# A change to a kernel

A Trainium2 kernel in raw Bass. Each change is traced through the code before it is run; then its result is given, and at the end why.

## The inputs

From the reference program:

~~~python
D_MODEL = 1024
BATCH = 1
SEQ = 256
DEPTH = 1
DEC_BATCH = 8
DEC_SEQ = 8
PAST_LEN = 2048
PAGE_SIZE = 128
SSD_D_INNER = D_MODEL
SSD_HEADDIM = 64
SSD_HEADS = SSD_D_INNER // SSD_HEADDIM
SSD_GROUPS = 2
SSD_STATE = 128
SSD_CONV = 4
SSD_CHUNK = 128
SSD_CONV_DIM = SSD_D_INNER + 2 * SSD_GROUPS * SSD_STATE
S5_WIDTH = D_MODEL
S5_GROUP = 16
S5_GROUPS = S5_WIDTH // S5_GROUP
S5_STATE = 64
IN_PROJ_SPLITS = (
    SSD_D_INNER,
    SSD_D_INNER + SSD_CONV_DIM,
    SSD_D_INNER + SSD_CONV_DIM + SSD_HEADS,
    SSD_D_INNER + SSD_CONV_DIM + SSD_HEADS + S5_WIDTH,
    SSD_D_INNER + SSD_CONV_DIM + SSD_HEADS + S5_WIDTH + D_MODEL,
)
IN_PROJ_DIM = SSD_D_INNER + SSD_CONV_DIM + SSD_HEADS + S5_WIDTH + 2 * D_MODEL
MEM_LEN = 256
MEM_HEADS = 4
MEM_HEAD_DIM = D_MODEL // MEM_HEADS
MOE_GROUPS = 4
MOE_EXPERTS_PER_GROUP = 8
MOE_TOP_K = 2
MOE_D_FF = D_MODEL // 2
NORM_EPS = 1e-6
kernel_name = 'hybrid_ssd_s5_memxattn_hmoe_step'
~~~

The reference program's inputs, by name, type and shape:

~~~text
x_prompt: float32 [1, 256, 1024]
x_sample: float32 [8, 8, 1024]
state_conv: float32 [1, 8, 3, 1536]
state_ssd: float32 [1, 8, 16, 64, 128]
state_s5_re: float32 [1, 8, 64, 64]
state_s5_im: float32 [1, 8, 64, 64]
cache_mem_k: float32 [1, 8, 256, 4, 256]
cache_mem_v: float32 [1, 8, 256, 4, 256]
mem_prompt: float32 [1, 256, 1024]
norm_mix_g: float32 [1, 1024]
w_in: float32 [1, 1024, 5648]
conv_w: float32 [1, 4, 1536]
conv_b: float32 [1, 1536]
ssd_dt_bias: float32 [1, 16]
ssd_a_log: float32 [1, 16]
ssd_d: float32 [1, 16]
ssd_norm_g: float32 [1, 1024]
w_ssd_branch: float32 [1, 1024, 1024]
s5_lambda_re: float32 [1, 64, 64]
s5_lambda_im: float32 [1, 64, 64]
s5_log_step: float32 [1, 64]
s5_b_re: float32 [1, 64, 64, 16]
s5_b_im: float32 [1, 64, 64, 16]
s5_c_re: float32 [1, 64, 16, 64]
s5_c_im: float32 [1, 64, 16, 64]
s5_d: float32 [1, 1024]
w_glu: float32 [1, 1024, 2048]
b_glu: float32 [1, 2048]
w_mix_out: float32 [1, 1024, 1024]
norm_mem_q_g: float32 [1, 1024]
norm_mem_kv_g: float32 [1, 1024]
w_mem_q: float32 [1, 1024, 1024]
w_mem_k: float32 [1, 1024, 1024]
w_mem_v: float32 [1, 1024, 1024]
w_mem_o: float32 [1, 1024, 1024]
norm_ffn_g: float32 [1, 1024]
w_router_group: float32 [1, 1024, 4]
b_router_group: float32 [1, 4]
w_router_expert: float32 [1, 1024, 32]
b_router_expert: float32 [1, 32]
w_exp_gate: float32 [1, 4, 8, 1024, 512]
w_exp_up: float32 [1, 4, 8, 1024, 512]
w_exp_down: float32 [1, 4, 8, 512, 1024]
norm_final_g: float32 [1024]
~~~

## The kernel

This version passes the check below. Parts that the changes do not touch are left out, as marked.

~~~python
from contextlib import ExitStack
import concourse.bass as bass
from concourse import mybir
F32 = mybir.dt.float32
F32R = mybir.dt.float32r
I32 = mybir.dt.int32
ACT = mybir.ActivationFunctionType
ALU = mybir.AluOpType
AX = mybir.AxisListType
P = 128
D = 1024
KT = D // P
NP, NS = 256, 64
T = NP + NS
NB, LS = 8, 8
# ... lines 16 to 18 left out
CT = CD // P
# ... lines 20 to 77 left out
RING = 6
STAT_SLOTS = 2
SPLIT_AT = 3 * 4096
Q = LS
NCK = T // Q
PCK = NP // Q
# ... lines 84 to 114 left out
LATE = {5: ["dtT"], 7: ["dt3"], 9: ["cs"]}
def plan():
    j = ["par"]
    j += [f"x{k}" for k in range(5)] + ["rx", "x5", "u50"]
    j += [f"u5{m}" for m in range(1, 6)]
    j += [f"m{c}{h}" for c in range(2) for h in range(2)]
    j += [f"u5{m}" for m in range(6, KT)]
    j += ["s5h", "cvs"]
    j += [f"ct{q}" for q in range(4)]
    j += STAGE
    for m in range(CT):
        j += [f"xbc{m}"] + LATE.get(m, [])
    j += ["ye0", "yo0", "ye1", "yo1", "kk0"]
    for ft in range(KT):
        j += [f"fy{ft}", f"ty{ft}"]
        if ft + 2 < KT:
            j += [f"ye{ft + 2}", f"yo{ft + 2}"]
        if ft == 0:
            j.append("kk1")
    j += ["ko00", "ko01", "ko10", "ko11"]
    j += ["z0", "s5o0", "s5o1", "z1"] + [f"nc{q}" for q in range(3)]
    j += ["cumT"]
    j.append("z2")
    j += [f"ecs{q}" for q in range(4)]
    for c in range(NC):
        j += [f"tr{c}0", f"tr{c}1", f"tb{c}", f"cb{c}"]
    j += [f"cs{hd}" for hd in range(4)]
    j += ["s00", "s01", "h00a", "h00b"]
    for t in range(KT):
        if t + 2 < KT:
            j += [f"cs{2 * t + 4}", f"cs{2 * t + 5}"]
# ... lines 146 to 152 stand in the diff
    j += [f"sb{m}" for m in range(KT)] + [f"gb{m}" for m in range(4, KT)]
    for h in range(2):
        j += [f"gv{m}" for m in range(4 * h, 4 * h + 4)] + [f"gg{m}" for m in range(4 * h, 4 * h + 4)]
    for u in range(4):
        j += [f"mx{u}{c}" for c in range(NC - (u == 3))]
        if u:
            j += [f"fq{2 * u - 2}", f"fq{2 * u - 1}"]
    j += [f"mx3{NC - 1}", "q0", "fq6", "fq7", "q1", "rsb"] + [f"q{m}" for m in range(2, KT)]
    j += ["sc0"] + [f"kt0{i}" for i in range(4)]
    for k in range(NB):
        if k < NB - 1:
            j.append(f"sc{k + 1}")
        j.append(f"pt{k}")
        if k:
            j.append(f"ot{k - 1}")
        j.append(f"sp{k}")
        if k < NB - 1:
            j += [f"kt{k + 1}{i}" for i in range(4)]
        j.append(f"ao{k}")
    j.append(f"ot{NB - 1}")
    for u in range(4):
        j += [f"o{u}{c}" for c in range(NC - (u == 3))]
        if u:
            j += [f"ft{2 * u - 2}", f"ft{2 * u - 1}"]
    j += [f"o3{NC - 1}", "ft6", "ft7", "lg", "rk"]
    return j
PLAN = plan()
RB = 6
BANK = {job: (n % RB, n // RB) for n, job in enumerate(PLAN)}
assert len(BANK) == len(PLAN)
LAST = {f"{kind}{i}": f"{kind}{4 * i + 3}" for kind, n in (("u5", 2), ("xbc", 3), ("mk", 2)) for i in range(n)}
LAST.update({f"mv{i}": f"mv{2 * i + 1}" for i in range(2)})
SEMS = (
# ... lines 186 to 188 left out
    "zs dtx sp_e dt_ready cs_in wdec etot bblk zf ze csm mt y_done ysq yr yn glu_used "
    "whi wlo hn_hi hn_lo yb_hi yb_lo u5_hi u5_lo mrg_hi mrg_lo q_hi q_lo ao_hi ao_lo diag rsb ssq rsn tn wrg nmax prn nmax_s pexp_s sb_full ob_full osb zeroed lgT rt_lg nm rt_a rt_e rt_m rt_d rt_x window npass "
    "raw_rest unit_done half_done hg rsf fys sil hid sel selw side4 side5 side6 side7 got4 got5 got6 got7 y_a y_b pass_done fy "
        "out_kv out_s5 out_st0 out_st1 out_st2 out_st3 out_hl ss_fin out_y out_y0"
).split()
def layer(nc, a, o):
    ctx = ExitStack()
    with ctx:
# ... lines 197 to 201 left out
        ring = sb("ring", [P, RING * 4096])
        work_at = (nc.sbuf_base + 31) // 32 * 32
        work = sb("work", [P, 23820])
# ... lines 205 to 208 left out
        slots = [ring[:, 4096 * i:4096 * (i + 1)] for i in range(RING)]
# ... lines 210 to 215 left out
        def r(at, *dims):
# ... lines 217 to 220 left out
            return view(ring[:, at:at + n], dims)
# ... lines 222 to 230 left out
        before = sb("before", [P, P])
        upto_s = sb("upto_s", [NS, NB, LS])
        same_s = sb("same_s", [NS, NB, LS])
# ... lines 234 to 279 left out
        def bank(job):
            return psum[BANK[job][0]]
        def got(eng, job):
            b, turn = BANK[job]
            eng.wait_ge(full[b], turn + 1)
        def done(eng, job):
            b, turn = BANK[job]
            eng.wait_ge(free[b], turn + 1)
        def emptied(ins, job):
            ins.then_inc(free[BANK[job][0]], 1)
# ... lines 290 to 312 left out
        xcT = w(9216, CT, T)
        mnT = w(13056, KT, MEM)
        cmat = [ring[:, 8192 + 4608 * i:12800 + 4608 * i] for i in range(2)]
        btab = [view(v[:, 0:4096], (HST, 2, Q, S5K)) for v in cmat]
        ctab = [view(v, (HST, 2, Q + 1, S5K)) for v in cmat]
        bT = view(ring[:, 17408:21504], (HST, 2, P))
        cnat = view(ring[:, 17408:19456], (2, KT, 2, S5N))
        sin = view(ring[:, 21504:24064], (2, NST, NCK))
        memraw = view(ring[:, 21504:23552], (2, D))
        yT = [view(ring[:, 21504 + 1024 * i:22528 + 1024 * i], (Q, 4, 2, S5K)) for i in range(2)]
        sls = view(ring[:, 24064:24576], (2, NB * NST))
        kbd = [view(ring[:, 17408:21504], (4, Q, P)), w(13056, 4, Q, P)]
        bx = w(15104, 2, NST, 2, S5K)
        btmp = w(15104, HST, Q, S5K)
        cn = w(17152, 2, NST, S5K)
        ug = w(18176, 8, KT * NCK)
        bnat = w(20736, 2, NST, S5K)
        bb = w(21760, 2, NST, S5K)
        hprev = w(20736, 2, NST, NCK)
        h0s = w(23296, 2, NB, NST)
        rot = w(9216, 2, NST, PCK)
        rottmp = w(11264, 2, NST, 16)
        rm = w(12032, NST, PCK)
        slt = w(11520, NB, NST)
        ctmp = [view(cmat[1][:, 0:2304], (HST, Q + 1, S5K)), w(9216, HST, Q + 1, S5K)]
        m1 = [view(v[:, 0:1024], (2, HST, PCK)) for v in cmat]
        m2 = [view(v[:, 1024:2048], (2, HST, PCK)) for v in cmat]
        cvin = [w(18176 + 347 * i, 347) for i in range(2)]
        cvout = [w(18870 + 344 * i, 344) for i in range(2)]
        scr = nc.dram_tensor("u5_scratch", (P, Q * KT * NCK), F32, kind="Internal").ap()
        kout = w(13056, 2, D)
        s5out = w(15104, 6, P)
        ncout = w(16128, CD)
        xdt = r(0, NC, D)
        wx = r(3072, NC, D)
        bblk = r(6144, 2, NB, P)
# ... lines 349 to 354 stand in the diff
        ecs = w(17664, KT, 192)
        btok = w(19200, NC, 2, P)
        cbT = w(19968, 2, T)
        dm = [w(20736 + T * i, T) for i in range(8)]
        cumT = w(23500, T)
        ytmp = w(23300, 192)
        dsm = of_early(12, NC, HEADS)
        dtx, dte, dtl, dtm, dt_, dtA, csk, tot, wend, etot = (dsm[:, i] for i in range(10))
        anegb = dsm[:, 10, 0]
        dtS = w(19584, T)
        zT = view(ring[:, 8192:8192 + KT * T], (KT, T))
        ysq = w(9216, KT, T)
        yv, yr0, yr1, rb = (w(21376 + 320 * i, T) for i in range(4))
        mrg = w(15616, KT, T)
        thB = [w(at, T) for at in (20736, 21056, 22656, 22976)] + [w(9216 + T * m, T) for m in range(4, KT)]
        val = w(11776, 4, T)
        th = [w(18176 + 320 * i, T) for i in range(2)]
        h = w(20736, NC, D)
        uhi = [usplit[:, 2 * CH * i:2 * CH * i + CH].rearrange("p (k n) -> p k n", k=KT) for i in range(2)]
        ulo = [usplit[:, 2 * CH * i + CH:2 * CH * (i + 1)].rearrange("p (k n) -> p k n", k=KT) for i in range(2)]
        def op(at):
            return view(ops[at][:, :], (KT, T))
        hn_hi, hn_lo = op(18176), op(0)
        yb_hi, yb_lo = op(9216), op(13056)
        u5_hi, u5_lo = (view(ops[at][:, :], (Q, KT, NCK)) for at in (13056, 2560))
        mrg_hi, mrg_lo = op(0), op(15616)
        q_hi, q_lo = op(18176), op(13056)
        ao_hi, ao_lo = op(0), op(15360)
        rsb = w(9216, T)
        diag = w(9536, NC, P)
        qT = w(2560, KT, T)
        kv = [view(slots[5], (2, 2, D)), view(ring[:, 8192:12288], (2, 2, D)), w(9216, 2, 2, D)]
# ... lines 387 to 407 left out
        raw = ([work[:, at:at + CH] for at in (9216, 11264)] + [ring[:, at:at + CH] for at in (20480, 22528)]
               + [work[:, 13312:13312 + CH]]
               + [ring[:, at:at + CH] for at in (8192, 10240, 4096, 6144, 0, 2048, 12288, 14336, 16384, 18432)]
# ... lines 411 to 432 left out
        def _(sp):
            sp.dma_start(xt[:, 0:2, :], a["x_prompt"][0].rearrange("(c p) d -> p c d", p=P)).then_inc(s["ld_x"], 16)
            sp.dma_start(xt[0:NS, 2, :], a["x_sample"].rearrange("b l d -> (b l) d")).then_inc(s["ld_x"], 16)
# ... lines 436 to 493 left out
            for t in range(KT):
                if t == 2:
                    sp.wait_ge(s["out_s5"], 128)
# ... lines 497 to 502 left out
            for n in range(BIDX["ga1"], len(BLOCKS)):
                load_block(n)
                if BLOCKS[n][0] == "mx0":
                    sp.wait_ge(s["glu_used"], 4)
                    sp.dma_start(h[:, 0:2, :], a["x_prompt"][0].rearrange("(c p) d -> p c d", p=P)).then_inc(s["ld_h"], 16)
                    sp.dma_start(h[0:NS, 2, :], a["x_sample"].rearrange("b l d -> (b l) d")).then_inc(s["ld_h"], 16)
# ... lines 509 to 576 left out
            sp.dma_start(o["yp"][0, P:NP, 0:BLK], fy[1][:, 0:BLK]).then_inc(s["out_y0"], 16)
        @block.gpsimd
        def _(pool):
            n = [0]
            def q(ins):
                n[0] += 1
                ins.then_inc(s["pool"], 1)
                pool.wait_ge(s["pool"], n[0])
# ... lines 585 to 589 left out
            for v, c in ((upto_s, 1.0), (same_s, 1.0), (sel16, 1.0), (dsm, 0.0)):
# ... lines 591 to 597 left out
            keep(upto_s[:, :, :], [[LS, NB], [1, LS]], 0, -1, 0.0)
            keep(upto_s[:, :, :], [[-LS, NB], [0, LS]], 0, 1, 0.0)
            keep(same_s[:, :, :], [[-LS, NB], [0, LS]], 0, 1, 0.0)
            keep(same_s[:, :, :], [[LS, NB], [0, LS]], LS - 1, -1, 0.0)
# ... lines 602 to 615 left out
            for k in range(1, 5):
                m = 2 ** k
                new, old = rot[:, :, :, m:2 * m], rot[:, :, :, 0:m]
                er = e[:, 3 + k, 0].unsqueeze(1).unsqueeze(3).to_broadcast([P, 2, NST, m])
                ei = e[:, 3 + k, 1].unsqueeze(1).unsqueeze(3).to_broadcast([P, 2, NST, m])
# ... lines 621 to 624 left out
            q(pool.tensor_copy(rm, s5p[:, 0].unsqueeze(2).to_broadcast([P, NST, PCK])))
# ... lines 626 to 628 left out
            pool.tensor_tensor(wr[:, :, :], wr[:, :, :], vec[:, V_FFN:V_FFN + KT].unsqueeze(2).to_broadcast([P, KT, NG + NG * NE]),
# ... lines 630 to 632 left out
            l8 = [lpow[:, ri, 0].unsqueeze(1).to_broadcast([P, NB, NST]) for ri in range(2)]
# ... lines 634 to 643 left out
            pool.dma_start(o["mv"][0, 0].rearrange("(c p) a d -> p c (a d)", p=P), vm).then_inc(s["out_kv"], 16)
            done(pool, "ko11")
            pool.dma_start(o["mk"][0, 0].rearrange("(c p) a d -> p c (a d)", p=P), kout).then_inc(s["out_kv"], 16)
            done(pool, "s5o1")
            done(pool, "s5o0")
            for ri, part in enumerate(("re", "im")):
                pool.dma_start(o[part + "p"].rearrange("l b (s h) n -> (l b s) (h n)", h=2),
                               s5out[0:NST, ri]).then_inc(s["out_s5"], 16)
                for k in range(2):
                    pool.dma_start(o[part + "s"].rearrange("l b (s h) n -> (l b s) (h n)", h=2)[P * k:P * (k + 1)],
                                   s5out[:, 2 + 2 * ri + k]).then_inc(s["out_s5"], 16)
            done(pool, "nc2")
            done(pool, "nc1")
            pool.dma_start(o["cvp"].rearrange("l b t n -> (l b t) n"), ncout[0:3]).then_inc(s["out_s5"], 16)
            pool.dma_start(o["cvs"].rearrange("l b t n -> (l b t) n"), ncout[3:27]).then_inc(s["out_s5"], 16)
            for t in range(KT):
                done(pool, f"ns{t}b")
# ... lines 661 to 664 left out
            for name, v in (("out_kv", 32), ("out_s5", 128), ("out_hl", 16), ("out_st0", 32),
# ... lines 666 to 668 left out
        def _(act):
            n = [0]
            def q(ins):
                n[0] += 1
                ins.then_inc(s["act"], 1)
                act.wait_ge(s["act"], n[0])
# ... lines 675 to 753 left out
            def conv_in(m):
# ... lines 755 to 759 left out
                act.activation(dst[:, 3:3 + NP], bank(job)[:, 0:NP], ACT.Copy)
                emptied(act.activation(dst[:, 259:347].rearrange("p (b l) -> p b l", b=NB)[:, :, 3:11],
                                       bank(job)[:, NP:T].rearrange("p (b l) -> p b l", b=NB), ACT.Copy), job)
            def conv_silu(m):
                act.wait_ge(s["convout"], m + 1)
                v = cvout[m % 2]
                act.activation(xcT[:, m, 0:NP], v[:, 0:NP], ACT.Silu)
                src = v[:, 256:344].rearrange("p (b l) -> p b l", b=NB)[:, :, 3:11]
                act.activation(xcT[:, m, NP:T].rearrange("p (b l) -> p b l", b=NB), src, ACT.Silu).then_inc(s["xc"], 1)
# ... lines 769 to 802 left out
            for m in range(2):
                for hf in range(2):
                    job = f"ko{m}{hf}"
                    got(act, job)
                    emptied(act.activation(kout[:, m, 512 * hf:512 * hf + 512], bank(job)[:, :], ACT.Copy), job)
# ... lines 808 to 822 left out
            act.activation(wend, dtl, ACT.Exp).then_inc(s["wdec"], 1)
            act.activation(etot, tot, ACT.Exp).then_inc(s["etot"], 1)
            keep_z(2)
            for i in range(4):
                got(act, f"ecs{i}")
                emptied(act.activation(ecs[:, 2 * i:2 * i + 2], bank(f"ecs{i}")[:, 0:384].rearrange("p (t l) -> p t l", t=2),
                                       ACT.Exp), f"ecs{i}")
            for c in range(NC):
                R = ROWS[c]
                got(act, f"tb{c}")
                emptied(act.activation(btok[0:R, c].rearrange("p g n -> p (g n)"), bank(f"tb{c}")[0:R, 0:256], ACT.Copy), f"tb{c}")
            def decay(t):
                for hd in (2 * t, 2 * t + 1):
                    job, v = f"cs{hd}", dm[hd % 8]
                    got(act, job)
                    if hd >= 8:
                        got(act, f"yi{(hd - 8) // 2}")
                    for c in range(NC):
                        cols = slice(P * c, P * c + ROWS[c])
                        ins = act.activation(v[:, cols], bank(job)[:, cols], ACT.Relu, scale=-1.0, bias=csk[:, c, hd:hd + 1])
                    emptied(ins, job)
                for hd in (2 * t, 2 * t + 1):
                    done(act, f"cs{hd}")
                    act.activation(dm[hd % 8], dm[hd % 8], ACT.Exp, scale=-1.0).then_inc(s["csm"], 1)
            def rest_z(m):
                act.wait_ge(s["zf"], m - 2)
                act.activation(zT[:, m], psum[6 + (m - 3) % 2][:, 0:T], ACT.Copy).then_inc(s["ze"], 1)
            decay(0)
            decay(1)
            rest_z(3)
            for g in range(2):
                got(act, f"s0{g}")
# ... lines 855 to 867 stand in the diff
                if u < UNITS:
                    n = SPLIT0 + u // 2
                    act.wait_ge(w_in_sem[n % STAT_SLOTS], loads(n))
                    if u >= 2:
                        got(act, UNIT_LAST[u - 2])
                    act.activation(uhi[u % 2], unit_raw(u), ACT.Copy).then_inc(s["whi"], 1)
            got(act, "yi7")
# ... lines 875 to 881 stand in the diff
            rest_z(7)
            act.wait_ge(s["out_st1"], 32)
            for i in range(2):
                got(act, f"hl{i}")
                emptied(act.activation(hlo[:, 4 * i:4 * i + 4].rearrange("p t n -> p (t n)"), bank(f"hl{i}")[:, :],
                                       ACT.Copy), f"hl{i}")
            act.wait_ge(s["ze"], 5)
            act.activation(zT[:, :], zT[:, :], ACT.Silu).then_inc(s["zs"], 1)
            for m in range(KT):
                act.wait_ge(s["y_done"], m + 1)
                act.activation(ysq[:, m], y[:, m], ACT.Square).then_inc(s["ysq"], 1)
            act.wait_ge(s["out_st2"], 32)
            act.wait_ge(s["out_st3"], 32)
            for m in range(KT):
                if m % 2 == 0 and m:
                    split_unit(unit_of("ga0") + m // 2 + 1)
                if m == 4:
                    got(act, "ss4")
                    emptied(act.activation(yr1, bank("ss4")[:, 0:T], ACT.Copy), "ss4")
                if m == 5:
                    done(act, "ssy")
                    act.activation(yr0, yv, ACT.Sqrt).then_inc(s["yr"], 1)
                if m == 6:
                    for k in range(KT):
                        act.wait_ge(s["yn"], k + 1)
                        act.activation(yb_hi[:, k], y[:, k], ACT.Copy).then_inc(s["yb_hi"], 1)
                got(act, f"ga{m}")
                emptied(act.activation(mrg[:, m], bank(f"ga{m}")[:, 0:T], ACT.Tanh, scale=0.5), f"ga{m}")
            def gate_b(m):
                got(act, f"gb{m}")
                emptied(act.activation(thB[m], bank(f"gb{m}")[:, 0:T], ACT.Tanh, scale=0.5), f"gb{m}")
# ... lines 913 to 1000 left out
            for k in range(NB):
# ... lines 1002 to 1013 left out
                else:
# ... lines 1015 to 1018 left out
                    attended(P, NP)
            done(act, f"ot{NB - 1}")
            attended(NP, T)
# ... lines 1022 to 1109 left out
            for i in range(2):
                ins = act.activation(fy[NC - 1][0:NS, BLK * i:BLK * (i + 1)], hg[i][0:NS], ACT.Copy, scale=rs[0:NS, NC - 1:NC])
            ins.then_inc(s["fys"], 1)
            act.wait_ge(s["fys"], 1)
            act.dma_start(o["ys"].rearrange("b l d -> (b l) d"), fy[NC - 1][0:NS]).then_inc(s["out_y"], 16)
            act.wait_ge(s["fy"], 4)
            act.dma_start(o["yp"][0, P:NP, BLK:D], fy[1][:, BLK:D]).then_inc(s["out_y"], 16)
        @block.tensor
        def _(pe):
            at = [0]
            def take(job):
                assert PLAN[at[0]] == job, (PLAN[at[0]], job)
                at[0] += 1
                b, turn = BANK[job]
                if turn:
                    pe.wait_ge(free[b], turn)
                return psum[b]
            def end(ins, job):
                ins.then_inc(full[BANK[job][0]], 1)
            def tr(out, in_, rows=P):
                return nc.tensor.transpose(out, in_, ident[0:rows, 0:rows])
# ... lines 1131 to 1152 left out
            def rows_of_x(b, k):
                for c in range(NC):
                    ins = tr(b[:, P * c:P * c + ROWS[c]], xt[0:ROWS[c], c, P * k:P * (k + 1)], ROWS[c])
                return ins
            pe.wait_ge(s["ld_x"], 32)
            for k in range(5):
                end(rows_of_x(take(f"x{k}"), k), f"x{k}")
                if k == 2:
                    pe.wait_ge(s["ld_vec"], 16 * 9)
                    tr(par[:, 0:124], vecrow[0:124], 124)
                    pe.wait_ge(s["rows"], 1)
                    for i in range(3):
                        tr(par[:, 124 + NST * i:124 + NST * (i + 1)], lamrow[0:NST, i], NST)
                    end(tr(par[:, 220:228], ddrow[0:KT], KT), "par")
# ... lines 1167 to 1175 left out
            def memory_in(c):
                pe.wait_ge(s["xn"], c + 3)
                for hf in range(2):
                    b = take(f"m{c}{hf}")
                    for j in range(4):
                        ins = tr(b[:, P * j:P * (j + 1)], xn[c][:, P * (4 * hf + j):P * (4 * hf + j + 1)])
                    end(ins, f"m{c}{hf}")
# ... lines 1183 to 1198 left out
            for ri in range(2):
                for k in range(2):
                    ins = tr(b[:, 256 * ri + P * k:256 * ri + P * (k + 1)], st_nat[:, ri, k])
            end(ins, "s5h")
            b = take("cvs")
            for k in range(CT):
                ins = tr(b[:, 24 * k:24 * k + 24], cv_nat[0:24, P * k:P * (k + 1)], 24)
            end(ins, "cvs")
            for i in range(4):
                b = take(f"ct{i}")
                for k in range(2):
                    for ri in range(2):
                        ins = tr(b[:, P * (2 * k + ri):P * (2 * k + ri + 1)],
# ... lines 1212 to 1230 left out
            for job in STAGE:
# ... lines 1232 to 1238 left out
                elif kind == "bt":
                    b = take(job)
                    pe.wait_ge(s["btab"], m // 8 + 1)
                    for k in range(2):
                        for ri in range(2):
                            st = 2 * m + k
                            ins = tr(b[:, P * (2 * k + ri):P * (2 * k + ri + 1)],
# ... lines 1246 to 1250 left out
            al = [ones[:, :], ones[:, :], same_s[:, :, :].rearrange("p b l -> p (b l)")]
            for m in range(CT):
                proj("xbc", m, hnT, T)
                if m == 5:
                    b = take("dtT")
                    pe.wait_ge(s["ld_small"], 16 * 8)
                    for k in range(KT):
                        r0 = 32 * (k % 4)
                        ins = nc.tensor.matmul(b[r0:r0 + 32, 0:T], wdt[:, k], hnT[:, k], start=(k < 4), stop=(k >= 4))
# ... lines 1260 to 1299 left out
            def chunk_sum(ft):
# ... lines 1301 to 1310 left out
                for i in range(Q):
                    ins = tr(b[:, NCK * i:NCK * (i + 1)], yT[ft % 2][0:NCK, Q - 1 - i].rearrange("p s h k -> p (s h k)"), NCK)
# ... lines 1313 to 1322 left out
            for m in range(2):
                for hf in range(2):
                    b = take(f"ko{m}{hf}")
                    for j in range(4):
                        ins = tr(b[:, P * j:P * (j + 1)], kT[:, 4 * hf + j, P * m:P * (m + 1)])
                    end(ins, f"ko{m}{hf}")
            proj("z", 0, hnT, T)
            b = take("s5o0")
            for ri in range(2):
                ins = tr(b[0:NST, P * ri:P * (ri + 1)], slp[:, ri])
# ... lines 1333 to 1335 left out
            for ri in range(2):
                for k in range(2):
                    ins = tr(b[:, P * (2 * ri + k):P * (2 * ri + k + 1)], sls[:, ri, P * k:P * (k + 1)])
# ... lines 1339 to 1341 left out
            for i in range(3):
                b = take(f"nc{i}")
                for j in range(4):
                    ins = tr(b[0:27, P * j:P * (j + 1)], last3[:, 4 * i + j])
# ... lines 1346 to 1356 left out
            bs = [take(f"ecs{i}") for i in range(4)]
            for k in range(2):
                for i in range(4):
# ... lines 1360 to 1364 left out
                    if k:
                        end(ins, f"ecs{i}")
# ... lines 1367 to 1378 left out
            for c in range(NC):
                R, c0 = ROWS[c], P * c
                for i in range(2):
                    b = take(f"tr{c}{i}")
                    for j in range(4):
                        ins = tr(b[0:R, P * j:P * (j + 1)], xcT[:, 4 * i + j, c0:c0 + R])
                    end(ins, f"tr{c}{i}")
                b = take(f"tb{c}")
                for g in range(2):
                    ins = tr(b[0:R, P * g:P * (g + 1)], xcT[:, 8 + g, c0:c0 + R])
                end(ins, f"tb{c}")
                b = take(f"cb{c}")
                for g in range(2):
                    ins = nc.tensor.matmul(b[0:R, P * g:P * g + R], xcT[:, 8 + g, c0:c0 + R], xcT[:, 10 + g, c0:c0 + R],
# ... lines 1393 to 1395 left out
            def decays(t):
                bs = [take(f"cs{hd}") for hd in (2 * t, 2 * t + 1)]
                for b, hd in zip(bs, (2 * t, 2 * t + 1)):
                    r0 = 32 * (hd % 4)
                    end(nc.tensor.matmul(b[:, 0:T], ident[r0:r0 + 32, r0 + 16 + hd:r0 + 17 + hd].to_broadcast([32, P]),
                                         cumT[r0:r0 + 32], start=True, stop=True), f"cs{hd}")
            decays(0)
            decays(1)
            rest_z(6, KT)
            done(pe, "tr21")
            done(pe, "tb2")
            for g in range(2):
                b = take(f"s0{g}")
                end(nc.tensor.matmul(b[:, :], btok[:, 0, g], wx[:, 0, 512 * g:512 * g + 512], start=True, stop=True), f"s0{g}")
            def old_states(t):
                pe.wait_ge(s[f"ld_st{t % 4}"], 16 * (t // 4 + 1))
                for hf, k in (("a", 0), ("b", 4)):
                    b = take(f"h0{t}{hf}")
                    for j in range(4):
                        ins = tr(b[:, P * j:P * (j + 1)], hbuf[t % 4][:, k + j])
                    end(ins, f"h0{t}{hf}")
            old_states(0)
            for i in range(4):
                g = i // 2
                for t in (2 * i, 2 * i + 1):
                    if t + 2 < KT:
                        decays(t + 2)
                    b = take(f"yi{t}")
                    pe.wait_ge(s["mt"], 2 * t + 2)
                    for c in range(NC):
                        R = ROWS[c]
                        for q_ in range(2):
                            hd = 2 * t + q_
                            ins = nc.tensor.matmul(b[64 * q_:64 * q_ + 64, P * c:P * c + R], xdt[0:R, c, HD * hd:HD * (hd + 1)],
                                                   dm[hd % 8][0:R, P * c:P * c + R], start=True, stop=True)
                    end(ins, f"yi{t}")
                    rest_z(KT + 3 * t, KT + 3 * t + 1)
# ... lines 1433 to 1452 stand in the diff
            rest_z(4 * KT, 5 * KT)
            done(pe, "s11")
            for i in range(2):
                b = take(f"hl{i}")
                for j in range(4):
                    ins = tr(b[:, P * j:P * (j + 1)], hl[:, P * (4 * i + j):P * (4 * i + j + 1)])
                end(ins, f"hl{i}")
            def proj_split(kind, m, hi_, lo_, ready=None):
                job, u = f"{kind}{m}", unit_of(f"{kind}{m // 4}", m % 4 // 2)
                b = take(job)
                pe.wait_ge(s["wlo"], u + 1)
                for k in range(KT):
                    if ready:
                        pe.wait_ge(s[ready], k + 1)
                    wh, wl = (v[u % 2][:, k, P * (m % 2):P * (m % 2 + 1)] for v in (uhi, ulo))
                    nc.tensor.matmul(b[:, 0:T], wh, hi_[:, k], start=(k == 0), stop=False)
                    nc.tensor.matmul(b[:, 0:T], wh, lo_[:, k], start=False, stop=False)
                    ins = nc.tensor.matmul(b[:, 0:T], wl, hi_[:, k], start=False, stop=(k == KT - 1))
                end(ins, job)
            def tok_part(kind, i, c, hi_, lo_, b, k0, k1):
                R, u = ROWS[c], unit_of(f"{kind}0") + i
                pe.wait_ge(s["wlo"], u + 1)
                for k in range(k0, k1):
                    th_, tl_ = (v[:, k, P * c:P * c + R] for v in (hi_, lo_))
                    nc.tensor.matmul(b[0:R, 0:256], th_, uhi[u % 2][:, k], start=(k == 0), stop=False)
                    nc.tensor.matmul(b[0:R, 0:256], th_, ulo[u % 2][:, k], start=False, stop=False)
                    ins = nc.tensor.matmul(b[0:R, 0:256], tl_, uhi[u % 2][:, k], start=False, stop=(k == KT - 1))
                return ins
            def tok_split(kind, i, c, hi_, lo_):
                job = f"{kind}{i}{c}"
                end(tok_part(kind, i, c, hi_, lo_, take(job), 0, KT), job)
            for m in range(KT):
                if m == 4:
                    b = take("ss4")
                    pe.wait_ge(s["ysq"], KT)
                    for k in range(KT):
                        r0 = 32 * (k % 4)
                        ins = nc.tensor.matmul(b[r0:r0 + 32, 0:T], ones[:, 0:32], ysq[:, k], start=(k < 4), stop=(k >= 4))
# ... lines 1491 to 1508 left out
            def rows_in(k):
                b = take(f"fq{k}")
                for c in range(NC):
                    done(pe, f"mx{k // 2}{c}")
                    ins = tr(b[:, P * c:P * c + ROWS[c]], h[0:ROWS[c], c, P * k:P * (k + 1)], ROWS[c])
# ... lines 1514 to 1555 left out
            def keys(bb):
                K = kv[bb % 3][:, 0]
                pe.wait_ge(s[f"ld_k{bb % 3}"], 16 * (bb // 3 + 1))
                for i in range(4):
                    b = take(f"kt{bb}{i}")
                    for k in range(2):
                        for m in range(2):
                            ft = 2 * i + k
                            ins = tr(b[:, 256 * k + P * m:256 * k + P * (m + 1)], K[:, m, P * ft:P * (ft + 1)])
# ... lines 1565 to 1575 left out
            def sample_scores(bb):
# ... lines 1577 to 1580 left out
                cols = slice(NP + LS * bb, NP + LS * (bb + 1))
                for hd in range(MH):
                    for k in range(2):
                        ins = nc.tensor.matmul(psum[6][32 * hd:32 * hd + LS, 0:MEM], qT[:, 2 * hd + k, cols],
                                               kbT[bb % 2][:, 2 * hd + k], start=(k == 0), stop=(k == 1))
                ins.then_inc(s["sb_full"], 1)
            def sample_out(bb):
                b = take(f"ot{bb}")
                pe.wait_ge(s["osb"], bb + 1)
                for k in range(2):
                    ins = tr(b[:, P * k:P * (k + 1)], oS[:, P * k:P * (k + 1)])
# ... lines 1592 to 1596 left out
            for k in range(NB):
# ... lines 1598 to 1602 left out
                for i in range(2):
                    ins = tr(b[:, P * i:P * (i + 1)], pr[k % 2][:, P * i:P * (i + 1)])
# ... lines 1605 to 1609 left out
                for i in range(2):
                    ins = tr(b[:, P * i:P * (i + 1)], spr[k % 2][:, P * i:P * (i + 1)])
# ... lines 1612 to 1626 left out
                for h_ in range(MH):
                    for i in range(2):
                        ins = nc.tensor.matmul(psum[7][32 * h_:32 * h_ + LS, 0:MD], spT[k % 2][:, i, 32 * h_:32 * h_ + LS],
# ... lines 1630 to 1634 left out
            def features(k):
                b = take(f"ft{k}")
                for c in range(NC):
                    done(pe, f"o{k // 2}{c}")
                    ins = tr(b[:, P * c:P * c + ROWS[c]], h[0:ROWS[c], c, P * k:P * (k + 1)], ROWS[c])
                end(ins, f"ft{k}")
            def logits(k):
# ... lines 1642 to 1644 left out
                r0 = 64 * (k % 2)
                ins = nc.tensor.matmul(psum[6][r0:r0 + NG + NG * NE, 0:T], wr[:, k], tT[k], start=(k < 2), stop=(k >= KT - 2))
# ... lines 1647 to 1699 left out
            with pe.Fori(0, npass) as rr:
# ... lines 1701 to 1774 left out
                def weights_in(i):
                    b = side(f"W{i}")
                    pe.wait_ge(s["selw"], rr * NQ + (i + 1))
                    for c in range(NC):
                        R = ROWS[c]
                        ins = tr(b[:, P * c:P * c + R], selw[0:R, c].rearrange("p x n -> p (x n)"), R)
                    full_(ins, f"W{i}")
                def turn(i):
                    b = side(f"T{i}")
                    pe.wait_ge(s["hid"], rr * NQ + (i + 1))
                    for j in range(4):
                        ins = tr(b[:, P * j:P * (j + 1)], hh[:, j])
# ... lines 1787 to 1816 left out
        def _(dve):
            n = [0]
            def q(ins):
                n[0] += 1
                ins.then_inc(s["dve"], 1)
                dve.wait_ge(s["dve"], n[0])
# ... lines 1823 to 1840 left out
            dve.tensor_copy(lamrow[0:NST, 2].rearrange("p (h n) -> p h n", h=2), lsrow[0:NST].unsqueeze(2).to_broadcast([NST, 2, 64]))
            dve.tensor_copy(ddrow[0:KT].rearrange("p (h n) -> p h n", h=2),
                            dd8[0:KT].unsqueeze(2).to_broadcast([KT, 2, 64])).then_inc(s["rows"], 1)
            dve.wait_ge(s["ld_x"], 32)
            q(TT(junk2[0:NS], xt[0:NS, 2], xt[0:NS, 2], ALU.mult))
            q(dve.tensor_reduce(ss[0:NS, 2:3], junk2[0:NS], AX.X, ALU.add))
# ... lines 1847 to 1887 left out
            def turned(kind, c, R, dst, v0):
                for hf in range(2):
                    job = f"{kind}{c}{hf}"
                    got(dve, job)
                    emptied(TT(dst[:, 4 * hf:4 * hf + 4, P * c:P * c + R],
                               bank(job)[:, :].rearrange("p (k l) -> p k l", k=4)[:, :, 0:R],
                               vec[:, v0 + 4 * hf:v0 + 4 * hf + 4].unsqueeze(2).to_broadcast([P, 4, R]), ALU.mult), job)
# ... lines 1895 to 1926 left out
            crb, cib = (v.unsqueeze(2).to_broadcast([P, NST, S5K]) for v in (cr, ci))
# ... lines 1928 to 1939 left out
            for m in (1, 2, 4):
                new, old = lpow[:, :, Q - 2 * m:Q - m], lpow[:, :, Q - m:Q]
                pr_, pi_ = (lpow[:, ri, Q - m].unsqueeze(1).unsqueeze(2).to_broadcast([P, 2, m, NST]) for ri in range(2))
# ... lines 1943 to 1946 left out
            def step_in(i):
                sts, out = slice(HST * i, HST * (i + 1)), btab[i]
                pw = [lpow[:, ri, 1:Q + 1, sts].rearrange("p j s -> p s j").unsqueeze(3).to_broadcast([P, HST, Q, S5K])
                      for ri in range(2)]
                bv = [bb[:, ri, sts].unsqueeze(2).to_broadcast([P, HST, Q, S5K]) for ri in range(2)]
# ... lines 1952 to 1999 left out
            def step_out(i):
                sts, out, tmp = slice(HST * i, HST * (i + 1)), ctab[i], ctmp[i]
                pw = [lpow[:, ri, :, sts].rearrange("p j s -> p s j").unsqueeze(3).to_broadcast([P, HST, Q + 1, S5K])
                      for ri in range(2)]
                cv = [cn[:, ri, sts].unsqueeze(2).to_broadcast([P, HST, Q + 1, S5K]) for ri in range(2)]
# ... lines 2005 to 2024 left out
            for m in range(CT):
                conv(m)
                if m == 7:
                    got(dve, "dt3")
                    dve.wait_ge(s["ld_small"], 16 * 8)
                    TT(dtx[:, 0:2], bank("dt3")[:, 0:32].rearrange("p (c n) -> p c n", c=2),
                       dtb[:, :].unsqueeze(1).to_broadcast([P, 2, HEADS]), ALU.add)
                    emptied(TT(dtx[0:NS, 2], bank("dt3")[0:NS, 32:48], dtb[0:NS, :], ALU.add), "dt3")
# ... lines 2033 to 2035 left out
                if m == 8:
# ... lines 2037 to 2040 left out
                    STT(out=dtA, in0=dt_, scalar=-1.0, in1=anegb.unsqueeze(1).to_broadcast([P, NC, HEADS]),
                        op0=ALU.mult, op1=ALU.mult).then_inc(s["dt_ready"], 1)
                if m == 10:
                    got(dve, "cs")
                    for dst, c0 in ((csk, 0), (tot, 48)):
                        dve.tensor_copy(dst[:, 0:2], bank("cs")[:, c0:c0 + 32].rearrange("p (c n) -> p c n", c=2))
                        ins = dve.tensor_copy(dst[0:NS, 2], bank("cs")[0:NS, c0 + 32:c0 + 48])
# ... lines 2048 to 2050 left out
            def block_taps(ft):
# ... lines 2052 to 2057 left out
                ins = TT(out, tap.unsqueeze(2).to_broadcast([P, Q, 8, S5K]),
                         mask.unsqueeze(1).unsqueeze(3).to_broadcast([P, Q, 8, S5K]), ALU.mult)
# ... lines 2060 to 2062 left out
                else:
                    q(ins)
                own = kbd[ft // 4][:, ft % 4, Q - 1]
                STT(out=own, in0=ident[:, :], scalar=vec[:, V_D5 + ft:V_D5 + ft + 1], in1=own, op0=ALU.mult, op1=ALU.add)\
                    .then_inc(s["kbd"], 1)
            def chunk_outputs(ft):
                done(dve, f"fy{ft}")
                got(dve, f"ty{ft}")
                v = u5T[:, :, ft]
                emptied(TT(v, v, bank(f"ty{ft}")[:, 0:T].rearrange("p (j c) -> p j c", j=Q), ALU.add), f"ty{ft}")
            for ft in range(6):
                block_taps(ft)
            for ft in range(KT):
                chunk_outputs(ft)
                if ft + 6 < KT:
                    block_taps(ft + 6)
            dve.wait_ge(s["wdec"], 1)
            q(TT(wend, wend, dt_, ALU.mult))
            for c in range(NC):
                R = ROWS[c]
                for i in range(2):
                    job = f"tr{c}{i}"
                    got(dve, job)
                    src = bank(job)[0:R, :].rearrange("p (n d) -> p n d", n=8)
                    cols, hs = slice(512 * i, 512 * i + 512), slice(8 * i, 8 * i + 8)
                    TT(xdt[0:R, c, cols].rearrange("p (n d) -> p n d", n=8), src,
                       dt_[0:R, c, hs].unsqueeze(2).to_broadcast([R, 8, HD]), ALU.mult)
                    emptied(TT(wx[0:R, c, cols].rearrange("p (n d) -> p n d", n=8), src,
                               wend[0:R, c, hs].unsqueeze(2).to_broadcast([R, 8, HD]), ALU.mult), job)
                job = f"cb{c}"
                got(dve, job)
                emptied(TT(cbT[0:R, :, P * c:P * c + R], bank(job)[0:R, 0:2 * P].rearrange("p (g l) -> p g l", g=2)[:, :, 0:R],
# ... lines 2095 to 2110 stand in the diff
                    dve.wait_ge(s["csm"], hd + 1)
# ... lines 2112 to 2120 stand in the diff
                    q(TT(hb, hb, ecs[:, t, P:192].rearrange("p (b l) -> p b l", b=NB)[:, :, LS - 1:LS].to_broadcast([P, NB, P]),
                         ALU.mult))
# ... lines 2123 to 2138 stand in the diff
                     etot[:, 1, 8 * g:8 * g + 8].unsqueeze(2).to_broadcast([P, 8, HD]), ALU.mult))
                got(dve, f"s1{g}")
                emptied(TT(hl[:, cols], hl[:, cols], bank(f"s1{g}")[:, :], ALU.add), f"s1{g}")
            def split_unit(u):
                if u < UNITS:
                    dve.wait_ge(s["whi"], u + 1)
                    TT(ulo[u % 2], unit_raw(u), uhi[u % 2].bitcast(F32), ALU.subtract).then_inc(s["wlo"], 1)
            def low(part, high, whole, v, count):
                dve.wait_ge(s[part + "_hi"], count)
                TT(v(high[1]), v(whole), v(high[0]).bitcast(F32), ALU.subtract).then_inc(s[part + "_lo"], 1)
            split_unit(0)
            dve.wait_ge(s["zf"], 5)
            for k in range(KT):
                low("hn", (hn_hi, hn_lo), hnT, lambda x: x[:, k], k + 1)
            split_unit(1)
            dve.wait_ge(s["zs"], 1)
            for m in range(KT):
                TT(y[:, m], y[:, m], zT[:, m], ALU.mult).then_inc(s["y_done"], 1)
            split_unit(2)
            split_unit(3)
            got(dve, "ssy")
            emptied(TS(yv, bank("ssy")[:, 0:T], 1.0 / (32 * D), EPS, ALU.mult, ALU.add), "ssy")
            dve.wait_ge(s["yr"], 1)
            q(dve.reciprocal(yr0, yr0))
            q(TT(yr1, yr0, yr0, ALU.mult))
            q(TT(yr1, yr1, yv, ALU.mult))
            q(TS(yr1, yr1, -0.5, 1.5, ALU.mult, ALU.add))
            q(TT(rb, yr0, yr1, ALU.mult))
            for m in range(KT):
                STT(out=y[:, m], in0=y[:, m], scalar=vec[:, V_SSD + m:V_SSD + m + 1], in1=rb, op0=ALU.mult, op1=ALU.mult)\
                    .then_inc(s["yn"], 1)
                if m == 3:
# ... lines 2171 to 2266 left out
            def sample_out(b):
                got(dve, f"ot{b}")
                emptied(dve.tensor_copy(
                    aoT[:, :, NP + LS * b:NP + LS * (b + 1)].rearrange("p (h k) l -> p k h l", k=2),
                    bank(f"ot{b}")[:, 0:256].rearrange("p (k h l) -> p k h l", k=2, h=MH)[:, :, :, 0:LS]), f"ot{b}")
# ... lines 2272 to 2278 left out
            for k in range(NB):
# ... lines 2280 to 2295 left out
                else:
                    low("ao", (ao_hi, ao_lo), aoT, lambda x: x[:, :, 0:P], 1)
                    low("ao", (ao_hi, ao_lo), aoT, lambda x: x[:, :, P:NP], 2)
            sample_out(NB - 1)
            low("ao", (ao_hi, ao_lo), aoT, lambda x: x[:, :, NP:T], 3)
# ... lines 2301 to 2336 left out
            def first_max(step, src, k, mx, out):
                step(dve.tensor_reduce(top(mx), src, AX.X, ALU.max))
                step(TT(rt[:, 3, :, 0:k], src, wide(top(mx), k), ALU.is_equal))
                step(STT(out=rt[:, 5, :, 0:k], in0=rt[:, 3, :, 0:k], scalar=-99.0,
                         in1=iota[:, 0:k].unsqueeze(1).to_broadcast([P, NC, k]), op0=ALU.mult, op1=ALU.add))
# ... lines 2342 to 2348 left out
            q(TT(rte, lgE.rearrange("p c (g e) -> p c g e", g=NG), oh.unsqueeze(3).to_broadcast([P, NC, NG, NE]), ALU.mult))
# ... lines 2350 to 2354 left out
            TT(om, oh.unsqueeze(3).to_broadcast([P, NC, NG, NE]), rt[:, 22].unsqueeze(2).to_broadcast([P, NC, NG, NE]),
# ... lines 2356 to 2362 left out
            def chosen(i):
                return TT(sel[i % 2], ranks[:, :].unsqueeze(1).unsqueeze(1).to_broadcast([P, NC, EX, ES]),
                          plc[:, :, EX * i:EX * (i + 1)].unsqueeze(3).to_broadcast([P, NC, EX, ES]), ALU.is_equal)
# ... lines 2366 to 2380 left out
            with dve.Fori(0, npass) as rr:
# ... lines 2382 to 2393 left out
                def weigh(i):
# ... lines 2395 to 2398 left out
                    TT(selw, sel[i % 2], comb[:, :, k:k + EX].unsqueeze(3).to_broadcast([P, NC, EX, ES]), ALU.mult).then_inc(
# ... lines 2400 to 2404 left out
                def experts_in(i):
# ... lines 2406 to 2408 left out
                    taken(TT(xs[i % 2][:, v].rearrange("p k x n -> p k (x n)"), b[:, :].rearrange("p (k n) -> p k n", k=4),
                             g2[:, v].unsqueeze(2).to_broadcast([P, 4, P]), ALU.mult), f"X{i}.{r_}")
# ... lines 2411 to 2428 left out
                def weighted(half):
                    b, n_ = USE[f"S{NQ - 1}.{2 * NC - 2 + half}"]
                    dve.wait_ge(s[f"got{b}"], rr * USES[b] + (n_ + 1))
                    TT(hg[half][0:NS], h[0:NS, NC - 1, BLK * half:BLK * (half + 1)], gfin[half][0:NS], ALU.mult).then_inc(s["hg"], 1)
# ... lines 2433 to 2488 left out
_OUTS = [
    ("yp", (1, NP, D)), ("ys", (NB, LS, D)), ("cvp", (1, 1, 3, CD)), ("ssdp", (1, 1, HEADS, HD, STATE)),
# ... lines 2491 to 2509 left out
~~~

## The check

Each version is built for the chip and then run in the instruction-level simulator with its race detector on. The run must end, and the outputs must be finite and agree with the reference within bounds. A version can fail by a data race, a semaphore race, a deadlock, NaN or inf, wrong values, a read of memory that it has not written, or a refusal by the build. The simulator fills memory that was never written with NaN and refuses most reads of bytes that still belong to an earlier tile.

## Change 1, to the kernel above

~~~diff
--- before.py
+++ after.py
@@ -146,7 +146,7 @@
         j.append(f"yi{t}")
         if t < KT - 1:
             j += [f"h0{t + 1}a", f"h0{t + 1}b"]
-        j += [f"yx{t}", f"ns{t}a", f"ns{t}b"]
+        j += [f"yw{t}", f"ns{t}a", f"ns{t}b", f"yx{t}"]
     j += ["s10", "s11", "hl0", "hl1"]
     j += [f"ga{m}" for m in range(4)] + ["ss4", "ga4", "ssy"]
     j += [f"ga{m}" for m in range(5, KT)] + [f"gb{m}" for m in range(4)]
@@ -349,6 +349,7 @@
         hbuf = [r(8192, NB, P), r(10240, NB, P), w(15616, NB, P), w(16640, NB, P)]
         h0T = r(9216, NB, P)
         s0T = r(11264, D)
+        ywT = [ring[:, 10752 + 256 * i:11008 + 256 * i] for i in range(2)]
         hl = r(8192, D)
         hlo = r(10240, KT, P)
         y = w(13056, KT, T)
@@ -855,13 +856,17 @@
                 emptied(act.activation(s0T[:, 512 * g:512 * g + 512], bank(f"s0{g}")[:, :], ACT.Copy), f"s0{g}")
             for t in range(KT):
                 if t:
-                    got(act, f"yx{t - 1}")
+                    got(act, f"yw{t - 1}")
                 for hf, k in (("a", 0), ("b", 4)):
                     got(act, f"h0{t}{hf}")
                     emptied(act.activation(h0T[:, k:k + 4].rearrange("p b n -> p (b n)"), bank(f"h0{t}{hf}")[:, :],
                                            ACT.Copy), f"h0{t}{hf}")
                 if t + 2 < KT:
                     decay(t + 2)
+                got(act, f"yw{t}")
+                if t >= 2:
+                    got(act, f"yx{t - 2}")
+                emptied(act.activation(ywT[t % 2], bank(f"yw{t}")[:, 0:256], ACT.Copy), f"yw{t}")
                 if t in (3, 6):
                     rest_z(t // 3 + 3)
             def split_unit(u):
@@ -875,7 +880,7 @@
             split_unit(0)
             rest_z(6)
             got(act, "s11")
-            done(act, "ns7b")
+            done(act, "yx7")
             for k in range(KT):
                 act.activation(hn_hi[:, k], hnT[:, k], ACT.Copy).then_inc(s["hn_hi"], 1)
             split_unit(1)
@@ -1433,20 +1438,27 @@
                     if t < KT - 1:
                         old_states(t + 1)
                     rest_z(KT + 3 * t + 1, KT + 3 * t + 2)
-                    b = take(f"yx{t}")
-                    done(pe, "s01")
-                    nc.tensor.matmul(b[:, 0:P], s0T[:, P * t:P * (t + 1)], xcT[:, 10 + g, P:2 * P], start=True, stop=True)
+                    b = take(f"yw{t}")
                     done(pe, f"h0{t}b")
                     for k in range(NB):
-                        ins = nc.tensor.matmul(b[:, P + LS * k:P + LS * (k + 1)], h0T[:, k],
-                                               xcT[:, 10 + g, NP + LS * k:NP + LS * (k + 1)], start=True, stop=True)
-                    end(ins, f"yx{t}")
+                        r0, hf = 32 * (k % 4), k // 4
+                        ins = nc.tensor.matmul(b[r0:r0 + 32, P * hf:P * (hf + 1)],
+                                               xcT[:, 10 + g, NP + 32 * hf:NP + 32 * (hf + 1)], h0T[:, k],
+                                               start=True, stop=True)
+                    end(ins, f"yw{t}")
                     rest_z(KT + 3 * t + 2, KT + 3 * t + 3)
                     pe.wait_ge(s["bblk"], 1)
                     for hf, k in (("a", 0), ("b", 4)):
                         b, toks = take(f"ns{t}{hf}"), slice(LS * k, LS * k + 32)
                         end(nc.tensor.matmul(b[:, :], wx[toks, 2, P * t:P * (t + 1)], bblk[toks, g, k:k + 4],
                                              start=True, stop=True), f"ns{t}{hf}")
+                    b = take(f"yx{t}")
+                    done(pe, "s01")
+                    nc.tensor.matmul(b[:, 0:P], s0T[:, P * t:P * (t + 1)], xcT[:, 10 + g, P:2 * P], start=True, stop=True)
+                    done(pe, f"yw{t}")
+                    for hf in range(2):
+                        ins = tr(b[:, P + 160 * hf:2 * P + 160 * hf], ywT[t % 2][:, P * hf:P * (hf + 1)])
+                    end(ins, f"yx{t}")
             for g in range(2):
                 b = take(f"s1{g}")
                 end(nc.tensor.matmul(b[:, :], btok[:, 1, g], wx[:, 1, 512 * g:512 * g + 512], start=True, stop=True), f"s1{g}")
@@ -2095,16 +2107,7 @@
                            (upto[:, :], upto[:, :], upto_s[:, :, :].rearrange("p b l -> p (b l)"))[c].unsqueeze(1).to_broadcast(
                                [R, 2, R]), ALU.mult), job)
             done(dve, "tb2")
-            for g in range(2):
-                ins = TT(bblk[0:NS, g], btok[0:NS, 2, g].unsqueeze(1).to_broadcast([NS, NB, P]),
-                         same_s[:, :, 0:1].to_broadcast([NS, NB, P]), ALU.mult)
-            ins.then_inc(s["bblk"], 1)
             done(dve, "cb2")
-            done(dve, "ecs3")
-            done(dve, "s01")
-            dve.wait_ge(s["out_kv"], 32)
-            dve.wait_ge(s["out_s5"], 128)
-            dve.wait_ge(s["etot"], 1)
             def masked(t):
                 for hd in (2 * t, 2 * t + 1):
                     v, g = dm[hd % 8], hd // 8
@@ -2112,9 +2115,17 @@
                     TT(v[:, 0:NP], v[:, 0:NP], cbT[:, g, 0:NP], ALU.mult)
                     TT(v[0:NS, NP:T], v[0:NS, NP:T], cbT[0:NS, g, NP:T], ALU.mult).then_inc(s["mt"], 1)
             masked(0)
+            masked(1)
+            for g in range(2):
+                ins = TT(bblk[0:NS, g], btok[0:NS, 2, g].unsqueeze(1).to_broadcast([NS, NB, P]),
+                         same_s[:, :, 0:1].to_broadcast([NS, NB, P]), ALU.mult)
+            ins.then_inc(s["bblk"], 1)
+            done(dve, "ecs3")
+            dve.wait_ge(s["out_kv"], 32)
+            dve.wait_ge(s["out_s5"], 128)
             for i in range(4):
                 for t in (2 * i, 2 * i + 1):
-                    if t + 1 < KT:
+                    if 2 <= t + 1 < KT:
                         masked(t + 1)
                     hb = hbuf[t % 4]
                     got(dve, f"h0{t}b")
@@ -2123,16 +2134,22 @@
                     got(dve, f"yi{t}")
                     emptied(STT(out=y[:, t], in0=xcT[:, t], scalar=lam[:, 96 + t:97 + t], in1=bank(f"yi{t}")[:, 0:T],
                                 op0=ALU.mult, op1=ALU.add), f"yi{t}")
-                    got(dve, f"yx{t}")
-                    emptied(TT(ytmp, ecs[:, t], bank(f"yx{t}")[:, 0:192], ALU.mult), f"yx{t}")
-                    done(dve, f"yx{t}")
-                    q(TT(y[:, t, P:T], y[:, t, P:T], ytmp, ALU.add))
                     for hf, k in (("a", 0), ("b", 4)):
                         job = f"ns{t}{hf}"
                         got(dve, job)
                         emptied(TT(hb[:, k:k + 4], hb[:, k:k + 4], bank(job)[:, :].rearrange("p (b n) -> p b n", b=4),
                                    ALU.add), job)
+                    got(dve, f"yx{t}")
+                    TT(ytmp[:, 0:P], ecs[:, t, 0:P], bank(f"yx{t}")[:, 0:P], ALU.mult)
+                    emptied(TT(ytmp[:, P:192].rearrange("p (h c l) -> p h c l", h=2, c=4),
+                               ecs[:, t, P:192].rearrange("p (h c l) -> p h c l", h=2, c=4),
+                               bank(f"yx{t}")[:, P:P + 320].rearrange("p (h c l) -> p h c l", h=2, c=4)[:, :, :, 0:LS],
+                               ALU.mult), f"yx{t}")
+                    done(dve, f"yx{t}")
+                    q(TT(y[:, t, P:T], y[:, t, P:T], ytmp, ALU.add))
             dve.wait_ge(s["out_st0"], 32)
+            done(dve, "s01")
+            dve.wait_ge(s["etot"], 1)
             for g in range(2):
                 cols = slice(512 * g, 512 * g + 512)
                 q(TT(hl[:, cols].rearrange("p (n d) -> p n d", n=8), s0T[:, cols].rearrange("p (n d) -> p n d", n=8),
~~~

### Trace

1. Hunks in order.
 - Plan: `yx{t}` leaves its place before the ns pair; `yw{t}` takes that place and `yx{t}` follows `ns{t}b`. There are now 9 bank jobs per middle trip instead of 8, on 6 banks.
 - Buffers: `ywT`, two [128,256] pieces of ring, columns 10752 to 11264.
 - ACT: the guard on `h0T` becomes `got yw{t-1}`; a copy of bank `yw{t}` into `ywT[t%2]` is added; the guard before `hn_hi` becomes `done yx7`.
 - PE: eight state matmuls with operands swapped, then two transposes into the `yx` bank.
 - DVE: the `bblk` build and several waits move; `masked(1)` is hoisted; the `yx` evacuation follows the ns adds and has a strided read.

2. Shapes of `yw`. For sample k, `r0 = 32*(k%4)` and `hf = k//4`. The stationary operand is `xcT[:,10+g]` over 32 tokens (four samples) and the moving operand is `h0T[:,k]`, 128 columns. The output is 32 rows by 128 columns. Sample k's own tokens are rows 8*(k%4)..+8 of those 32, so with c=k%4 the wanted row is 32c+8c+l = 40c+l. The other rows are cross-sample products and are discarded. All 128 partitions by 256 columns get written, so the ACT copy `bank(f"yw{t}")[:, 0:256]` reads nothing unwritten.

3. Transposes and read. hf=0 goes to columns 128..256 and hf=1 to 288..416. DVE reads P+160h+40c+l with l<8. For c=3 and l=7 that is offset 127, inside each transposed 128. Columns 256..287 and 416..447 lie in the view, but the `0:LS` slice never reaches them. ecs columns P:192 are 64 = 2*4*8, in order sample 4h+c, token l. The indices agree.

4. Do the `start=True` matmuls hurt each other? Per the Trainium skill's PSUM page, start clears written bits over the bank and the written quadrants, not data. Every `yw` matmul is a complete group (start and stop), so the hf=1 start leaves hf=0 data intact. In `yx` the s0T matmul is complete before the transposes, and its data stays too. All operands use 128 rows, so there are no differing row tiles. Output starts are 0/32/64/96, legal column tiles.

5. Is `ywT` free memory? Read literally, `hbuf[1] = r(10240, NB, P)` covers 10240..11264 and would overlap. But `zT` is ring 8192..10752 and is written by `rest_z(3)` and later ones while `hbuf[0] = r(8192, ...)` is live. In the passing version, identity addressing would destroy states. So `r` must place its offsets elsewhere in the ring; its lines are left out, and the exact map is not visible. `ywT` is addressed on `ring` directly, starting exactly at zT's end.

6. Earlier users of ring 10752..11264: `cmat[0]` (8192..12800), whose `ctab[0]` serves the S5 jobs. Those PE jobs precede `yw0`, and PE matmuls complete in program order, so `got(act, "yw0")` covers PE reads. Later users are raw units at ring 10240 and `kv[1]`. Both also overlap zT's tail, which DVE reads at `y_done`, after `yx7` in DVE order, so a load safe for zT is safe for `ywT`. SP's loading lines and the place of `vm` are left out.

7. Bank order, counting cs0=0: cs1..3=1..3, s00=4, s01=5, h00a=6, h00b=7, cs4=8, cs5=9, yi0=10, h01a=11, h01b=12, yw0=13, ns0a=14, ns0b=15, yx0=16. Each job needs the one six earlier emptied.
 - cs4, cs5: need cs2, cs3, ACT `decay(1)`. yi0: needs s00 (ACT) and mt≥2 (`masked(0)`). h01a, h01b: s01, h00a, ACT.
 - yw0: h00b, ACT trip 0. ns0a, ns0b: cs4, cs5 by `decay(2)`, which ACT does before waiting for yw0. yx0: yi0 by DVE, which reads yi0 before ns.
 No loop of waits.

8. Trip 1: cs6=17 needs h01a, ACT after `got yw0`; yi1=19 needs yw0 copied; h02a, h02b=20,21 need ns0a, ns0b; yw1=22 needs yx0 by DVE; ns1a, ns1b need cs6, cs7, `decay(3)`; yx1=25 needs yi1. Trip 2: yw2=31 needs yx1; `decay(4)` waits `got yi0`; ACT then waits yw2 and yx0. All earlier in PE order.

9. Last trips: yi6=62 needs h06a; h07a, h07b=63,64 need h06b, yw5; yw6=65 needs ns5a; ns6b=67 needs yx5; yx6=68 needs yi6. yi7=69 needs h07a; yw7=70 needs h07b; ns7a=71 needs yw6; yx7=73 needs ns6b. s10=74 needs yx6. PE's `take` order matches the plan at each step, so its assert holds. ACT's `rest_z(4)` at t=3 needs z units through 15, issued in trip 2; `rest_z(5)` at t=6 needs unit 23, issued in trip 5.

10. Hoisted `masked(1)` needs csm 4, ACT `decay(1)`, before any ACT wait on the loop. It precedes `bblk`, which PE needs only at ns0a. The `done cb2` line still stands before it for cbT. dm was already written by ACT, so dropping the wait on outputs exposes no new bytes there.

11. Moved waits: `ecs3`, `out_kv` and `out_s5` remain ahead of the first hb and y writes. `s01` and `etot` now follow the loop; the DVE loop reads neither `s0T` nor `etot`, and both waits precede the hl update. PE keeps its own `done(pe, "s01")`.

12. WAR on `h0T`: ACT overwrites it after `got yw{t-1}`, the last reader now. On `ywT`: trip t writes after `got yx{t-2}`, the transposes that read it. PE reads after `done yw{t}`. Does `hn_hi` (18176..20736) overwrite ecs too early? The last ecs read is now the yx7 multiply, and `done(act, "yx7")` waits for it.

13. `ytmp` gets two writes; the increment sits on the second, and VectorE is strict FIFO. `done(dve, yx{t})` precedes the add, and `q` holds the next trip's overwrite. The y STT precedes both. The ns adds follow the `q` on hb, so reordering leaves values unchanged.

14. Weighing: placement, indices, bank cycle and reuse guards close on the printed lines. The riskiest access is the ACT write of `ywT` at ring 10752; reuse is closed by `got(act, f"yx{t - 2}")`, and its emptiness rests on the zT argument, with `r`, `vm` and the loads unseen. The forecast is a pass.

Verdict before the run: it passes the check (chance of passing: 82 in 100).

### Result

The version passed the check. It also gave the right result on a Trainium2 chip.

## Why change 1 passed

A near version failed with a data race:

~~~text
RaceCondition: Single-core race (core 0)
WRITE(ops18176_56) without proper synchronization with prior op READ(work) which is DVE instruction #385, but this WRITE is only synchronized with DVE instructions through #384.
Prior Instruction I-8353 : DVE TensorTensor wait:S[full3]>=36 out=[dt.float32@work_set+23300:[[23820, 128], [1, 128]]] in=[dt.float32@work_set+19008:[[23820, 128], [1, 128]], dt.float32@bank3_set:[[512, 128], [1, 128]]] op=AluOpType.mult 
Current Instruction I-1236 : ACT Activation out=[dt.float32r@ops18176_56_set+640:[[2560, 128], [1, 320]]] in=[dt.float32@work_set+640:[[23820, 128], [1, 320]], 0, 1, 0] func=ActivationFunctionType.Copy  update:S[hn_hi]++1
~~~

From that version to this one:

~~~diff
--- before.py
+++ after.py
@@ -881,5 +881,5 @@
             rest_z(6)
             got(act, "s11")
-            done(act, "ns7b")
+            done(act, "yx7")
             for k in range(KT):
                 act.activation(hn_hi[:, k], hnT[:, k], ACT.Copy).then_inc(s["hn_hi"], 1)
~~~

The break that the near version shows is at `hn_hi`. `op(18176)` spans work columns 18176 to 20736 and lies over `ecs` at 17664 to 19200. DVE now reads `ecs[:, t]` for `yx{t}` after both `ns{t}` adds, so `yx7` is the last `ecs` read. `done(act, "yx7")` holds ACT until `emptied(...)` on the second of the two `yx7` multiplies has incremented. The first multiply stands ahead of it on the same engine, and the Trainium skill states that VectorE is strict FIFO.

The near version kept `done(act, "ns7b")`. Its message names that pair. The prior read starts at 19008 = 17664 + 7·192, which is `ecs[:, 7]`, and the output at 23300 is `ytmp`. The write is `hn_hi[:, 2]`, columns 18816 to 19136, which covers all 128 columns read. Synchronization "only ... through #384" fits the `ns7b` add, the instruction just before the first multiply, #385.

In the kernel before the change the `yx7` multiply preceded the `ns7b` add on DVE, so the old wait covered it. The deciding rule comes from the code and the message: of the incrementing engine's own work, a wait covers only what that engine has done up to the increment.

The trace in hindsight. Step 12 decided it: "the last `ecs` read is now the yx7 multiply, and `done(act, "yx7")` waits for it". That is the pair in the near version's message. In the message, `full3>=36` puts `yx7` at job 35·6 + 3 = 213; by step 9's count of 73 places `cs0` would be job 140, which the printed lines cannot check because `STAGE` is left out.

Steps 5 and 6 rested on left-out lines: the body of `r`, the loads and the place of `vm`, with an inference from `zT`. The pass settles the placement of `ywT` for the simulator, and the correct chip result agrees with it. Step 9's z-unit counts also use `rest_z` on PE, whose body is left out.

To carry over. When a change moves an engine's last read of a buffer behind other work on that engine, check every later overwrite of those bytes, overlapping views under other names included, and see that its wait names an increment at or after the moved read.
